# A change to a kernel

A Trainium2 kernel in raw Bass. Each change is traced through the code before it is run; then its result is given, and at the end why.

## The inputs

From the reference program:

~~~python
D_MODEL = 1024
BATCH = 1
SEQ = 512
DEPTH = 1
GRID_W = 64
CTX_LEN = 256
SSD_HEADS = 8
SSD_HEAD_DIM = 64
SSD_INNER = SSD_HEADS * SSD_HEAD_DIM
SSD_STATE = 64
SSD_GROUPS = 2
SSD_CONV = 5
SSD_XBC = SSD_INNER + 2 * SSD_GROUPS * SSD_STATE
SSD_COLS = SSD_INNER + SSD_XBC + 2 * SSD_HEADS
HG_HEADS = 4
HG_DK = 128
HG_DV = 128
HG_INNER = HG_HEADS * HG_DV
HG_COLS = 5 * HG_INNER
D_MIX = SSD_INNER + HG_INNER
IN_COLS = SSD_COLS + HG_COLS
CHUNK = 64
N_EXPERTS = 32
TOP_K = 4
D_FF = D_MODEL
SWIGLU_ALPHA = 1.702
SWIGLU_LIMIT = 7.0
MOE_BLOCK = 128
EPS = 1e-6
kernel_name = 'hybrid_ssd_hgrn2_moe_diffusion_block'
_drawn_inputs = setup_inputs
def setup_inputs(seed: int = 0) -> dict:
    key = jax.random.key(seed)
    ks = jax.random.split(key, 26)
    f32 = jnp.float32
    nrm = lambda k, shape, s: jax.random.normal(k, shape, f32) * s
    dt0 = jnp.exp(jax.random.uniform(ks[10], (DEPTH, 2, SSD_HEADS), f32, math.log(1e-3), math.log(1e-1)))
    return {
        'x': nrm(ks[0], (BATCH, SEQ, D_MODEL), 1.0),
        'c': nrm(ks[1], (BATCH, D_MODEL), 1.0),
        'ctx': nrm(ks[2], (BATCH, CTX_LEN, D_MODEL), 1.0),
        'c_ctx': nrm(ks[3], (D_MODEL,), 1.0),
        'ada_w': nrm(ks[4], (DEPTH, D_MODEL, 6 * D_MODEL), 0.5 * D_MODEL ** -0.5),
        'ada_b': nrm(ks[5], (DEPTH, 6 * D_MODEL), 0.02),
        'mix_pre_norm': 1.0 + nrm(ks[6], (DEPTH, D_MODEL), 0.02),
        'mix_post_norm': 1.0 + nrm(ks[7], (DEPTH, D_MODEL), 0.02),
        'w_in': nrm(ks[8], (DEPTH, D_MODEL, IN_COLS), D_MODEL ** -0.5),
        'w_out': nrm(ks[9], (DEPTH, D_MIX, D_MODEL), D_MIX ** -0.5),
        'ssd_conv_w': nrm(ks[11], (DEPTH, SSD_CONV, SSD_XBC), SSD_CONV ** -0.5),
        'ssd_conv_b': nrm(ks[12], (DEPTH, SSD_XBC), 0.02),
        'ssd_dt_bias': dt0 + jnp.log(-jnp.expm1(-dt0)),
        'ssd_a_log': jnp.log(jax.random.uniform(ks[13], (DEPTH, 2, SSD_HEADS), f32, 1.0, 16.0)),
        'ssd_d': 1.0 + nrm(ks[14], (DEPTH, SSD_HEADS), 0.1),
        'ssd_norm': 1.0 + nrm(ks[15], (DEPTH, SSD_INNER), 0.02),
        'hg_lb': 1.0 + nrm(ks[16], (DEPTH + 1, 2, HG_INNER), 0.1),
        'hg_norm': 1.0 + nrm(ks[17], (DEPTH, HG_INNER), 0.02),
        'ffn_pre_norm': 1.0 + nrm(ks[18], (DEPTH, D_MODEL), 0.02),
        'ffn_post_norm': 1.0 + nrm(ks[19], (DEPTH, D_MODEL), 0.02),
        'router_w': nrm(ks[20], (DEPTH, D_MODEL, N_EXPERTS), D_MODEL ** -0.5),
        'router_b': nrm(ks[21], (DEPTH, N_EXPERTS), 0.01),
        'moe_w1': nrm(ks[22], (DEPTH, N_EXPERTS, D_MODEL, 2 * D_FF), D_MODEL ** -0.5),
        'moe_b1': nrm(ks[23], (DEPTH, N_EXPERTS, 2 * D_FF), 0.02),
        'moe_w2': nrm(ks[24], (DEPTH, N_EXPERTS, D_FF, D_MODEL), D_FF ** -0.5),
        'moe_b2': nrm(ks[25], (DEPTH, N_EXPERTS, D_MODEL), 0.02),
    }
def setup_inputs(seed=0):
    import zlib
    import numpy as np
    out = dict(_drawn_inputs(seed))
    spreads = {}
    factors = {'ctx': 5.511,
     'c_ctx': 6.275,
     'mix_pre_norm': 2.938,
     'mix_post_norm': 3.113,
     'ssd_conv_b': 3.393,
     'ssd_norm': 4.904,
     'hg_lb': 8.0,
     'hg_norm': 5.884,
     'ffn_post_norm': 25.707,
     'router_b': 4.283,
     'moe_b1': 8.0,
     'moe_b2': 8.0,
     'ssd_d': 2.751}
    for name, (base, spread) in spreads.items():
        noise = np.random.default_rng([zlib.crc32(name.encode()), seed]).standard_normal(out[name].shape)
        drawn = base * np.exp(spread * noise) if base else spread * noise
        out[name] = __import__('jax').numpy.asarray(drawn.astype(out[name].dtype))
    for name, factor in factors.items():
        out[name] = (out[name] * factor).astype(out[name].dtype)
    return out
~~~

## The kernel

This version passes the check below. Parts that the changes do not touch are left out, as marked.

~~~python
from contextlib import ExitStack
import numpy as np
import concourse.bass as bass
from concourse import mybir
F32 = mybir.dt.float32
BF16 = mybir.dt.bfloat16
F16 = mybir.dt.float16
U32 = mybir.dt.uint32
ALU = mybir.AluOpType
ACT = mybir.ActivationFunctionType
AX = mybir.AxisListType.X
P = 128
D = 1024
KD = D // P
SEQ, CTX = 512, 256
GRID_W = 64
ROWS = SEQ // GRID_W
NL, NCX = SEQ // P, CTX // P
NT = NL + NCX
# ... lines 20 to 134 left out
def program(nc, x, ctx_in, cols, rows, w_ada, w_in, w_out, w_rt, w1, w2, bb, cf_in, cu_in, rc_in, out):
    with ExitStack() as es:
# ... lines 137 to 158 left out
        dts = sb("dts", [P, 5, NT, 16])
# ... lines 160 to 182 left out
        lac = at(CXR0, 2048, "p (d c n) -> p d c n", d=2, c=NCX)
        kc = at(CXR0 + 2048, 2048, "p (d c n) -> p d c n", d=2, c=NCX)
        cv = at(CXR0, 6 * CW, "p (m n) -> p m n", m=6)
        qT = at(QV0, 2048, "p (h t) -> p h t", h=HH)
        vv = at(QV0 + 2048, 3072, "p (c n) -> p c n", c=NT)
# ... lines 188 to 195 left out
        xt = at(S0, 6144, "p (b n) -> p b n", b=NT)
# ... lines 197 to 201 left out
        dtT = at(T0 + 3072, NT * P)
# ... lines 203 to 206 left out
        xs = at(S0, 3072, "p (t n) -> p t n", t=NT)
        Bt = at(S0 + 3072, 768, "p (t n) -> p t n", t=NT)
# ... lines 209 to 312 left out
        STEPS = [(0, 0), (0, 1), (1, 0), (1, 1)] + [s for t in range(NL - 1) for s in ((0, NCX + t), (1, NT - 1 - t))]
# ... lines 314 to 323 left out
        def _(sp):
# ... lines 325 to 351 left out
            for b in range(NT // 2):
# ... lines 353 to 358 left out
            sp.wait_ge(sem("x_turned"), 2 * NT)
# ... lines 360 to 464 left out
                nc.sync.dma_start(out[c * P:(c + 1) * P, :], fo[:, c]).then_inc(sem("out_done"), 16)
            sp.wait_ge(sem("out_done"), 16 * NL)
        @block.tensor
        def _(pe):
            mm = nc.tensor.matmul
            tp = nc.tensor.transpose
            def unit(u):
                name, j = u
                i = AT[group(u)]
                if i < 4:
                    pe.wait_ge(sem(f"ada_in{i}"), 16)
                else:
                    pe.wait_ge(sem(f"w_in{ROOM[group(u)]}"), 16 * ROUND[group(u)])
                if name.startswith("out"):
                    pe.wait_ge(sem("mix_read"), NL + j + 1)
                if name.startswith("out") and j:
                    pe.wait_ge(sem("x1_ready"), j)
                elif FREED[u] >= 0:
                    pe.wait_ge(sem("unit_read"), FREED[u] + 1)
                if name == "ada":
                    l = j % 4
                    b = ps[BANK[u]]
                    w = adaw[:, l] if j < 4 else Wk[ROOM[u]]
                    for k in range(2):
                        for g in range(4):
                            last = mm(b[32 * g:32 * g + 32, :], sc[:, 2 * l + k, :], w[:, k, g * 512:(g + 1) * 512],
                                      start=2 * l + k == 0, stop=2 * l + k == KD - 1)
                    last.then_inc(sem("unit_done"), 1)
                    return
                if u == ("dt", 0):
                    pe.wait_ge(sem("hn_mod"), 1)
                w, b = W[ROOM[group(u)]], ps[BANK[u]]
                if name == "dt":
                    for k in range(KD):
                        g = slice(32 * (k // 2), 32 * (k // 2) + 32)
                        mm(b[g, :], w[:, k, 240:272], hN[:, k, :], start=k % 2 == 0, stop=k % 2 == 1)
                        last = mm(ps[6][g, 0:CTX], w[:, k, 240:272], hT[:, k, 0:CTX], start=k % 2 == 0, stop=k % 2 == 1)
                    last.then_inc(sem("unit_done"), 1)
                    return
                if name == "ds":
                    pe.wait_ge(sem("unit_read"), NU["dt", 0] + 1)
                    for t in range(NT):
                        last = mm(b[:, t * 16:(t + 1) * 16], dtT[:, t * P:(t + 1) * P], quad[:, 16:32], start=True, stop=True)
                    last.then_inc(sem("unit_done"), 1)
                    return
                for k in range(KD):
                    if u == ("q", 0):
                        pe.wait_ge(sem("h_mod"), k + 1)
                    if name in ("ff", "fb", "v", "g"):
                        a = CTX + j * P if j < NL else (j - NL) * P
                        lhs = hT[:, k, a:a + P]
                        o, rhs = b, w[:, k, :]
                    elif name == "z":
                        o, lhs, rhs = b, hN[:, k, j * P:(j + 1) * P], w[:, k, :]
                    elif name == "q":
                        o, lhs, rhs = b, w[:, k, j * P:(j + 1) * P], hT[:, k, CTX:CTX + SEQ]
                    elif name in ("xl", "bl", "cl"):
                        a = dict(x=j * P, b=0, c=P)[name[0]]
                        o, lhs, rhs = b, w[:, k, a:a + P], hN[:, k, :]
                    elif name in ("xc", "bc"):
                        a = dict(x=j * P, b=0)[name[0]]
                        o, lhs, rhs = b[:, 0:CTX], w[:, k, a:a + P], hT[:, k, 0:CTX]
                    else:
                        o, lhs, rhs = b, mixT[:, k, j * P:(j + 1) * P], w[:, k, :]
                    last = mm(o, lhs, rhs, start=k == 0, stop=k == KD - 1)
                last.then_inc(sem("unit_done"), 1)
            def ada_turn():
                pe.wait_ge(sem("unit_read"), 4)
                for m in range(4):
                    last = tp(ps[3][:, m * P:(m + 1) * P], arow[:, m * P:(m + 1) * P], ident)
                last.then_inc(sem("arow_turned"), 1)
            pe.wait_ge(sem("consts_in"), 32)
            def turn_x(t):
                pe.wait_ge(sem("x_normed"), t + 1)
                for h in range(2):
                    n = 2 * t + h
                    if n >= 2:
                        pe.wait_ge(sem("h_read"), n - 1)
                    if n - 2 >= 2 * NCX:
                        pe.wait_ge(sem("hp_read"), n - 1 - 2 * NCX)
# ... lines 545 to 554 stand in the diff
                unit(u)
            lv = 0
            def sums(c):
                pe.wait_ge(sem("la_ready"), c + 1)
                if c:
                    pe.wait_ge(sem("hu_read"), HSUM[c])
                for d in range(2):
                    for h in range(HH):
                        sl = slice(h * HD, (h + 1) * HD)
                        last = mm(ps[3 + d][:, sl], la[:, d, c, sl], (le, ge)[d], start=True, stop=True)
                    last.then_inc(sem("g_done"), 1)
            sums(0)
            for c in range(NL):
                if c:
                    pe.wait_ge(sem("level_read"), 8 * c)
                for d in range(2):
                    for h in range(HH):
                        last = tp(ps[5 + d][:, h * P:(h + 1) * P], kk[:, d, c, h * HD:(h + 1) * HD], ident)
                    last.then_inc(sem("kt_done"), 1)
                pe.wait_ge(sem("kt_read"), 2 * (c + 1))
                for L in range(8):
                    pe.wait_ge(sem("level_ready"), lv + 1)
                    if lv >= 2:
                        pe.wait_ge(sem("level_read"), lv - 1)
                    for h in range(HH):
                        rhs = EE[:, lv % 2, 0, h, :] if L < 7 else qT[:, h, c * P:(c + 1) * P]
                        last = mm(ps[5 + lv % 2][:, h * P:(h + 1) * P], EE[:, lv % 2, 1, h, :], rhs, start=True, stop=True)
                    last.then_inc(sem("level_done"), 1)
                    lv += 1
                    if L == 0:
                        pe.wait_ge(sem("g_copied"), 2 * (c + 1))
                        pe.wait_ge(sem("g_read"), 2 * (c + 1))
                        for d in HDIRS[c]:
                            mm(ps[3 + d], (gt, lt)[d], la[:, d, c, :], start=True, stop=True).then_inc(sem("hd_done"), 1)
                    if (c, L) in FILL:
                        unit(FILL[c, L])
                    if L == 3:
                        pe.wait_ge(sem("unit_read"), NU["v", c] + 1)
                        pe.wait_ge(sem("hkw"), HSUM[c + 1])
                        for d in HDIRS[c]:
                            for h in range(HH):
                                sl = slice(h * HD, (h + 1) * HD)
                                last = mm(ps[3 + d][:, sl], tk[:, d, sl], vv[:, c, sl], start=True, stop=True)
                            last.then_inc(sem("hu_done"), 1)
                    if L == 5 and c + 1 < NL:
                        sums(c + 1)
                pe.wait_ge(sem("level_read"), lv)
                if c:
                    pe.wait_ge(sem("ho_read"), c)
                for h in range(HH):
                    sl = slice(h * HD, (h + 1) * HD)
                    last = mm(ps[7][:, sl], scr[:, h, :], vv[:, c, sl], start=True, stop=True)
                last.then_inc(sem("ho_done"), 1)
            pe.wait_ge(sem("la_ready"), NL + 1)
            pe.wait_ge(sem("hu_read"), HSUM[NL])
            back = list(BACK1)
            n = HSUM[NL]
            for d in range(2):
                for t in range(NCX):
                    pe.wait_ge(sem("hd_exp"), n)
                    far = 1 - t if t == d else None
                    last = mm(ps[3], (gt, lt)[d], lac[:, d, t, :], start=True, stop=far is None)
                    if far is not None:
                        last = mm(ps[3], ones, lac[:, d, far, :], start=False, stop=True)
                    last.then_inc(sem("hd_done"), 1)
                    n += 1
                    unit(back.pop(0))
                pe.wait_ge(sem("hkw"), n)
                for h in range(HH):
                    sl = slice(h * HD, (h + 1) * HD)
                    for t in range(NCX):
                        last = mm(ps[4 + d][:, sl], kc[:, d, t, sl], vv[:, NL + t, sl], start=t == 0, stop=t == NCX - 1)
                last.then_inc(sem("hctx_done"), 1)
            unit(back.pop(0))
            pe.wait_ge(sem("o_sum"), 1)
            pe.wait_ge(sem("ho_read"), NL)
            pe.wait_ge(sem("unit_read"), NU["ds", 0] + 1)
            for c in range(NL):
                if c >= 2:
                    pe.wait_ge(sem("o_sum"), c)
# ... lines 635 to 644 left out
            for d in range(2):
# ... lines 646 to 648 left out
                mm(ps[7][:, 256 + 32 * d:288 + 32 * d].rearrange("p (c n) -> p c n", n=8), (le, ge)[d], LG[:, NCX:, sl],
                   start=True, stop=True)
            mm(ps[7][:, 128:192].rearrange("p (c n) -> p c n", n=16), ones, LG[:, NCX:, :], start=True, stop=True)\
              .then_inc(sem("sdec_done"), 1)
            pe.wait_ge(sem("cv_ready"), 6)
            for t in range(NT):
                o = CX0 + t * P if t < NCX else (t - NCX) * P
# ... lines 656 to 675 left out
            pe.wait_ge(sem("xs_read"), NT)
# ... lines 677 to 699 left out
            def decays(m):
# ... lines 701 to 704 left out
                for d in range(2):
                    mm(ps[4 + d].rearrange("p (h t) -> p h t", h=HH), nidb, (gtb, ltb)[d].unsqueeze(1).to_broadcast([P, HH, P]),
                       start=True, stop=False)
                    for h in range(4):
                        a = 8 * d + 4 * g + h
                        last = mm(ps[4 + d][:, h * P:(h + 1) * P], LG[:, NCX + c, a:a + 1].to_broadcast([P, P]), (le, ge)[d],
# ... lines 711 to 715 left out
            def scores(m):
# ... lines 717 to 725 left out
                for h in range(4 * g, 4 * g + 4):
                    hs = slice(h * 64, (h + 1) * 64)
                    last = mm(ps[6][:, hs], ES[:, g, 0, h % 4, :], xs[:, NCX + c, hs], start=True, stop=True)
# ... lines 729 to 1076 left out
                pe.wait_ge(sem("act_ready"), n(4, 4))
                if more:
                    pe.wait_ge(sem("idx_ready"), n(2, 4))
                turn_act(7, 2)
                pe.wait_ge(sem("aT_ready"), n(4, 4))
                for s in range(2, 4):
                    if s % 2 == 0:
                        landed(8 + s // 2, n(32, 32))
                    down_light(s)
            for i in range(N_HEAVY):
                n = pair(i)
                do_heavy(n, SMALLS[i], i + 1 == N_HEAVY, i == 0)
                if SMALLS[i]:
                    do_small(n, rselS if SMALLS[i + 1] else rselL)
                else:
                    do_light(n)
            with pe.Fori(0, mids) as i:
                n = pair(i, N_HEAVY)
                do_mid(n)
                do_light(n)
            n = pair(mids, N_HEAVY)
            do_mid(n, False)
            do_light(n, False)
            pe.wait_ge(sem("gates_ready"), 2)
            pe.wait_ge(sem("placed_kept"), 1)
            pe.wait_ge(sem("y_ready"), n(2, 3))
            for c in range(NL):
                mm(ps[4 + c], picked[64:128, c * P:(c + 1) * P], yv[64:128, 0:512], start=True, stop=True).then_inc(sem("last_added"), 1)
                mm(ps[c], picked[0:64, c * P:(c + 1) * P], yv[0:64, 0:512], start=True, stop=False)
                pe.wait_ge(sem(f"fin_in{c}"), 16)
                for k in range(TOPK):
                    last = mm(ps[c], dg[:, c, k, :], fin[c][:, k, 0:512], start=False, stop=k == TOPK - 1)
                last.then_inc(sem("rows_summed"), 1)
        @block.scalar
        def _(act):
            A = nc.scalar.activation
            done = chained(act)
            act.wait_ge(sem("consts_in"), 32)
            act.wait_ge(sem("mod_ready"), 1)
            A(sc[:, :, 0:2], colv[:, CC["c"]].rearrange("p (k s) -> p k s", s=2), ACT.Silu).then_inc(sem("sc_ready"), 1)
            def read(u):
                name, j = u
                act.wait_ge(sem("unit_done"), NU[u] + 1)
                b = ps[BANK[u]]
                if name == "ada":
                    if j % 4 != 3:
                        if NU[u]:
                            act.wait_ge(sem("unit_read"), NU[u])
                        act.sem_inc(sem("unit_read"), 1)
                        return
                    if j > 3:
                        act.wait_ge(sem("arow_turned"), 1)
                    if j > 7:
                        act.wait_ge(sem("ada_out"), 16 * 4)
                    i = A(arow[:], b, ACT.Copy)
                elif name in ("ff", "fb"):
                    d = int(name == "fb")
                    i = A(kk[:, d, j, :] if j < NL else kc[:, d, j - NL, :], b, ACT.Sigmoid)
                elif name == "q":
                    i = A(qT[:, j, :], b, ACT.Silu)
                elif name == "v":
                    i = A(vv[:, j, :], b, ACT.Copy)
                elif name in ("xl", "bl", "cl", "xc", "bc"):
                    m = dict(x=j, b=4, c=5)[name[0]]
                    if CONVS.index(m) >= 2:
                        act.wait_ge(sem("conv_done"), CONVS.index(m) - 1)
                    else:
                        act.wait_ge(sem("raw_zeroed"), 1)
                    i = A(raw[:, m % 2, 2:2 + SEQ], b, ACT.Copy) if name[1] == "l" else \
                        A(raw[:, m % 2, 6 + SEQ:6 + SEQ + CTX], b[:, 0:CTX], ACT.Copy)
                elif name == "dt":
                    A(dtT[:, CTX:NT * P], b, ACT.Copy)
                    i = A(dtT[:, 0:CTX], ps[6][:, 0:CTX], ACT.Copy)
                elif name == "ds":
                    i = A(dts[:, 0].rearrange("p t n -> p (t n)"), b[:, 0:NT * 16], ACT.Copy)
                elif name == "g":
                    i = A(gg[:, j, :], b, ACT.Silu)
                else:
                    i = A(zz[:, j, :], b, ACT.Silu)
                i.then_inc(sem("unit_read"), 1)
# ... lines 1157 to 1162 stand in the diff
                for h in range(2):
                    n, c = 2 * t + h, t - NCX
                    act.wait_ge(sem("h_read"), n + 1)
                    to = hT[:, 4 * h:4 * h + 4, CTX:CTX + SEQ].rearrange("p k (g r) -> p k r g", r=ROWS)
                    src = ps[5 + n % 2].rearrange("p (k r g) -> p k r g", k=4, r=2)
                    for r in range(2):
# ... lines 1169 to 1180 stand in the diff
            act.wait_ge(sem("h_read"), 2 * NT)
            for k in range(KD):
                last = A(hN[:, k, :], hN[:, k, :], ACT.Identity, bias=mcol[:, k, 0:1], scale=Am[:, k, 0:1])
            last.then_inc(sem("hn_mod"), 1)
            act.wait_ge(sem("mod_ready"), 3)
            A(lbr.rearrange("p d n -> p (d n)"), lbraw[:, 0:1024], ACT.Sigmoid).then_inc(sem("sc_ready"), 1)
            for u in HEAD:
                read(u)
            def log_decay(c):
                act.wait_ge(sem("f_ready"), 2 * (c + 1))
                A(la[:, :, c, :], la[:, :, c, :], ACT.Ln).then_inc(sem("la_ready"), 1)
            def sums(c):
                if c:
                    act.wait_ge(sem("e_sub"), 7 * c)
                for d in range(2):
                    act.wait_ge(sem("g_done"), 2 * c + d + 1)
                    A(Gs[:, d].rearrange("p h t -> p (h t)"), ps[3 + d], ACT.Copy).then_inc(sem("g_copied"), 1)
            def level(c, L):
                act.wait_ge(sem("e_sub"), 7 * c + L + 1)
                e = EE[:, (8 * c + L) % 2].rearrange("p w h t -> p (w h t)")
                A(e, e, ACT.Exp).then_inc(sem("e_exp"), 1)
            log_decay(0)
            act.wait_ge(sem("bias_stored"), 48)
            sums(0)
            level(0, 0)
            for c in range(NL):
                if c:
                    act.wait_ge(sem("hu_done"), HSUM[c])
                for d in range(2):
                    A(eG[:, d].rearrange("p h t -> p (h t)"), ps[3 + d], ACT.Exp).then_inc(sem("g_read"), 1)
                for L in range(8):
                    if L + 1 < 7:
                        level(c, L + 1)
                    for f in range(7):
                        if (c, f) in FILL and FREAD[f] == L:
                            read(FILL[c, f])
                    if L == 2:
                        act.wait_ge(sem("heq"), 2 * (c + 1))
                        for d in HDIRS[c]:
                            act.wait_ge(sem("hd_done"), HSUM[c] + HDIRS[c].index(d) + 1)
                            A(tk[:, d, :], ps[3 + d], ACT.Exp).then_inc(sem("hd_exp"), 1)
                    if L == 3 and c + 1 < NL:
                        log_decay(c + 1)
                    if L == 4:
                        for d in HDIRS[c]:
                            act.wait_ge(sem("hu_done"), HSUM[c] + HDIRS[c].index(d) + 1)
                            A(kk[:, d, c, :], ps[3 + d], ACT.Copy).then_inc(sem("hu_read"), 1)
                if c + 1 < NL:
                    sums(c + 1)
                    level(c + 1, 0)
                act.wait_ge(sem("ho_done"), c + 1)
                A(vv[:, c, :], ps[7], ACT.Copy).then_inc(sem("ho_read"), 1)
            act.wait_ge(sem("f_ready"), 2 * NT)
            A(lac, lac, ACT.Ln).then_inc(sem("la_ready"), 1)
            back = list(BACK1)
            n = HSUM[NL]
            for m in range(2 * NCX):
                if m >= 2:
                    act.wait_ge(sem("hkw"), n - 1)
                act.wait_ge(sem("hd_done"), n + 1)
                A(tk[:, n % 2, :], ps[3], ACT.Exp).then_inc(sem("hd_exp"), 1)
                n += 1
                read(back.pop(0))
            t3 = dts[:, 3]
            act.wait_ge(sem("dt_ready"), 1)
            done(A(t3, t3, ACT.Exp, scale=-1.0), "dt_log")
            done(A(t3, t3, ACT.Ln, bias=1.0), "dt_log")
            A(eal[:], row["alog"], ACT.Exp).then_inc(sem("dt_log"), 1)
            def smooth(j):
                act.wait_ge(sem("conv_done"), j + 1)
                A(cv[:, CONVS[j]], cv[:, CONVS[j]], ACT.Silu).then_inc(sem("cv_ready"), 1)
            for m in range(4):
                while back[0] != ("xl", m):
                    read(back.pop(0))
                read(back.pop(0))
                read(back.pop(0))
                smooth(m)
            read(back.pop(0))
            smooth(4)
            smooth(5)
# ... lines 1261 to 1295 left out
            def square_rows(c):
# ... lines 1297 to 1301 left out
                act.wait_ge(sem("r_ms"), NT + 2 * c + 1)
# ... lines 1303 to 1305 left out
                act.wait_ge(sem("r_ms"), NT + 2 * c + 2)
# ... lines 1307 to 1383 left out
                gate_light(n(4, 3))
                keep_light(0, n(4, 3))
                if more:
                    act.wait_ge(sem("xg_turned"), n(3, 4))
                    spread_heavy(0)
                gate_light(n(4, 4))
                if not more:
                    A(ss[:, 2, 7:8], ones[:, 0:1], ACT.Sqrt)
                keep_light(1, n(4, 4))
                if more:
                    act.wait_ge(sem("xg_turned"), n(3, 5))
                    spread_heavy(1)
                act.wait_ge(sem("down"), n(8, 8))
                act.wait_ge(sem("heavy_moved"), n(1, 2))
                A(yv[:, 0:512], ps[4], ACT.Copy).then_inc(sem("y_ready"), 1)
            def do_small(n):
                gate_light(n(4, 4), 2)
                act.wait_ge(sem("act_turned"), n(4, 5))
                A(aTL[:, :, 0:SMALL].rearrange("p (g j) t -> p g j t", g=4),
                  ps[6][:, 0:256].rearrange("p (j g t) -> p g j t", j=2, g=4), ACT.Copy).then_inc(sem("aT_ready"), 2)
                for h in range(2):
                    act.wait_ge(sem("xg_turned"), n(3, 4 + h))
                    spread_heavy(h)
                act.wait_ge(sem("down"), n(8, 8))
                act.wait_ge(sem("heavy_moved"), n(1, 2))
                A(yv[:, 0:256], ps[4][:, 0:256], ACT.Copy).then_inc(sem("y_ready"), 1)
            for i in range(N_HEAVY):
                n = pair(i)
                for hf in range(2):
                    gate_heavy(n(4, hf + 1))
                    keep_heavy(hf, n(4, hf + 1))
                see_light(n)
                keep_y(n)
                if SMALLS[i]:
                    do_small(n)
                else:
                    do_light(n)
            with act.Fori(0, mids) as i:
                n = pair(i, N_HEAVY)
                gate_light(n(4, 1))
                see_light(n)
                keep_mid(n(4, 1))
                gate_heavy(n(4, 2))
                keep_rest(n(4, 2))
                keep_y(n, 768)
                do_light(n)
            n = pair(mids, N_HEAVY)
            gate_light(n(4, 1))
            see_light(n)
            keep_mid(n(4, 1))
            gate_heavy(n(4, 2))
            keep_rest(n(4, 2))
            act.wait_ge(sem("placed_turned"), 1)
            A(picked, ps[3], ACT.Copy).then_inc(sem("placed_kept"), 1)
            keep_y(n, 768)
            do_light(n, False)
            for c in range(NL):
                act.wait_ge(sem("f_sum"), c + 1)
                A(junk3[:, 512:D], fo[:, c, 512:D], ACT.Square, accum_out=ss[:, 0, 4 + c:5 + c])
                act.wait_ge(sem("rows_summed"), NL + c + 2)
                done(A(junk3[:, 0:512], ps[c], ACT.Square, accum_out=ss[:, 0, c:c + 1]), "r_sq")
                act.wait_ge(sem("r_ms"), NT + 2 * NL + c + 1)
                A(ss[:, 2, c:c + 1], ss[:, 1, c:c + 1], ACT.Sqrt, scale=1.0 / D).then_inc(sem("r_rt"), 1)
        @block.vector
        def _(v):
            tt, ts, stt, cp = nc.vector.tensor_tensor, nc.vector.tensor_scalar, nc.vector.scalar_tensor_tensor, nc.vector.tensor_copy
            done = chained(v)
            def mean(s, col, width, count):
                v.wait_ge(sem(f"{s}_sq"), count)
                done(ts(ss[:, 1, col], ss[:, 0, col], 1.0 / width, EPS, ALU.mult, ALU.add), f"{s}_ms")
                v.wait_ge(sem(f"{s}_rt"), count)
                done(nc.vector.reciprocal(ss[:, 1, col], ss[:, 2, col]), "v_chain")
            done(v.memset(sc[:], 0.0), "mod_ready")
            v.memset(ones3[:], 1.0)
            def norm_x(t):
                mean("r", slice(t, t + 1), D, t + 1)
                done(ts(xt[:, t, :], xt[:, t, :], ss[:, 1, t:t + 1], None, ALU.mult), "x_normed")
            def store_x(t):
                for h in range(2):
                    v.wait_ge(sem("x_turned"), 2 * t + h + 1)
                    ks = slice(4 * h, 4 * h + 4)
                    to = hT[:, ks, t * P:(t + 1) * P] if t < NCX else hN[:, ks, (t - NCX) * P:(t - NCX + 1) * P]
                    done(cp(to, ps[5 + (2 * t + h) % 2].rearrange("p (k t) -> p k t", k=4)), "h_read")
            for t in range(NT + 1):
                if t < NT:
                    norm_x(t)
                if t:
                    store_x(t - 1)
            v.wait_ge(sem("arow_turned"), 1)
            done(tt(mcol[:].rearrange("p (g m) s -> p g m s", g=4),
                    ps[3].rearrange("p (m g z) -> p g m z", m=4, g=4)[:, :, :, 0:2],
                    colv[:, CC["adb"]][:, 0:16].rearrange("p (g m) -> p g m", g=4).unsqueeze(3).to_broadcast([P, 4, 4, 2]), ALU.add), "v_chain")
            v.wait_ge(sem("consts_in"), 32)
            done(stt(Am[:], mcol[:, 8:16, :], 1.0, heads(colv[:, CC["mpre"]], 2), ALU.add, ALU.mult), "mod_ready")
            v.wait_ge(sem("hp_read"), 2 * NL)
            for k in range(KD):
                for s, o in ((1, hT[:, k, 0:CTX]), (0, hT[:, k, CTX:CTX + SEQ])):
                    last = ts(o, o, Am[:, k, s:s + 1], mcol[:, k, s:s + 1], ALU.mult, ALU.add)
                last.then_inc(sem("h_mod"), 1)
            v.wait_ge(sem("rows_in"), 16)
            done(tt(lbraw[:, 0:1024], lbraw[:, 0:1024], lbraw[:, 1024:2048], ALU.subtract), "mod_ready")
            v.wait_ge(sem("sc_ready"), 2)
            done(ts(oml, lbr, -1.0, 1.0, ALU.mult, ALU.add), "v_chain")
            def split_bias(n):
                b, r = bsrc[0:NE, :], n // 2
                if n == 0:
                    v.wait_ge(sem("bias_src"), 16)
                if n % 2 == 0:
                    done(cp(bparts[0:NE, r, :], b), "bias_split")
                else:
                    done(tt(b, b, bparts[0:NE, r, :], ALU.subtract), "bias_split")
            for n in range(5):
                split_bias(n)
            def forget(u):
                d, j = int(u[0] == "fb"), u[1]
                v.wait_ge(sem("unit_read"), NU[u] + 1)
                kd, ld = (kk[:, d, j], la[:, d, j]) if j < NL else (kc[:, d, j - NL], lac[:, d, j - NL])
                done(tt(ld, kd, oml[:, d], ALU.mult), "v_chain")
                done(tt(ld, ld, lbr[:, d], ALU.add), "v_chain")
                done(ts(kd, ld, -1.0, 1.0, ALU.mult, ALU.add), "f_ready")
            for u in HEAD:
                if u[0] == "q":
                    v.wait_ge(sem("unit_read"), NU[u] + 1)
                    done(ts(qT[:, u[1]], qT[:, u[1]], HD ** -0.5, None, ALU.mult), "v_chain")
                else:
                    forget(u)
            v.wait_ge(sem("post_in"), 32)
            done(nc.vector.tensor_reduce(quad[:], ident.rearrange("p (g j) -> p j g", g=4), AX, ALU.add), "v_chain")
            lv = 0
            def conv(m):
                cw, cb = colv[:, CC["cw"]], colv[:, CC["cb"]]
                r = raw[:, m % 2]
                done(ts(cv[:, m, :], r[:, 0:CW], cw[:, 5 * m:5 * m + 1], cb[:, m:m + 1], ALU.mult, ALU.add), "v_chain")
                for k in range(1, TAPS):
                    done(stt(cv[:, m, :], r[:, k:k + CW], cw[:, 5 * m + k:5 * m + k + 1], cv[:, m, :], ALU.mult, ALU.add),
                         "conv_done" if k == TAPS - 1 else "v_chain")
            for c in range(NL):
                cs = slice(c * P, (c + 1) * P)
                def halves(t, s):
                    w = t.rearrange("p h (b w s) -> p (h b) w s", w=2, s=s)
                    return w[:, :, 0, :], w[:, :, 1, :]
                def subtract(L, lv):
                    s = LEVELS[L]
                    if lv >= 2:
                        v.wait_ge(sem("level_done"), lv - 1)
                    gfl, gfr = halves(Gs[:, 0], s)
                    gbl, gbr = halves(Gs[:, 1], s)
                    ql, qr = halves(EE[:, lv % 2, 0], s)
                    kl, kr = halves(EE[:, lv % 2, 1], s)
                    sh = list(gfl.shape)
                    mf, mb = gfl[:, :, s - 1:s].to_broadcast(sh), gbr[:, :, 0:1].to_broadcast(sh)
                    tt(qr, gfr, mf, ALU.subtract)
                    tt(ql, gbl, mb, ALU.subtract)
                    tt(kl, mf, gfl, ALU.subtract)
                    tt(kr, mb, gbr, ALU.subtract).then_inc(sem("e_sub"), 1)
                def multiply(L, lv):
                    s = LEVELS[L]
                    v.wait_ge(sem("e_exp"), 7 * c + L + 1)
                    kl, kr = halves(EE[:, lv % 2, 1], s)
                    fl, _ = halves(kT[:, 0], s)
                    _, br = halves(kT[:, 1], s)
                    tt(EE[:, lv % 2, 0], EE[:, lv % 2, 0], qT[:, :, cs], ALU.mult)
                    tt(kl, kl, fl, ALU.mult)
                    tt(kr, kr, br, ALU.mult).then_inc(sem("level_ready"), 1)
                def keep(L, lv):
                    v.wait_ge(sem("level_done"), lv + 1)
                    src = ps[5 + lv % 2].rearrange("p (h t) -> p h t", h=HH)
                    if L == 0:
                        ins = cp(scr, src)
                    else:
                        ins = nc.vector.copy_predicated(scr, cu[:, L - 1, :].unsqueeze(1).to_broadcast([P, HH, P]), src)
# ... lines 1555 to 1595 left out
            for d in range(2):
                for t in range(NCX):
# ... lines 1598 to 1602 left out
            done(tt(r0, r0, row["dtb"].unsqueeze(1).to_broadcast([P, NT, 16]), ALU.add), "v_chain")
# ... lines 1604 to 1619 left out
            for j, m in enumerate(CONVS):
                v.wait_ge(sem("unit_read"), NU[{4: ("bc", 0), 5: ("cl", 0)}.get(m, ("xc", m))] + 1)
                conv(m)
                if j == 1:
                    v.wait_ge(sem("dt_log"), 3)
                    done(tt(dt_, dt_, t3, ALU.add), "dt_ready")
                    done(stt(lg_, dt_, -1.0, eal[:].unsqueeze(1).to_broadcast([P, NT, 16]), ALU.mult, ALU.mult), "dt_ready")
                    done(ts(r0, dt_, 1e-37, None, ALU.max), "dt_ready")
            for t in range(NT):
# ... lines 1629 to 1634 left out
            done(tt(tot[:, 1], r0[:, NCX:], tot[:, 1], ALU.subtract), "dt_ready")
# ... lines 1636 to 1667 left out
            for n, (d, t) in enumerate(STEPS):
# ... lines 1669 to 1675 left out
                else:
                    c = t - NCX
# ... lines 1678 to 1711 left out
            def finish_y(c):
                y = ys[:, c % 2]
                done(tt(split(yt), split(xs[:, NCX + c]), heads(row["dsk"]), ALU.mult), "v_chain")
# ... lines 1715 to 1731 left out
            def add_rows(c):
                n = NT + 2 * c + 1
# ... lines 1734 to 1965 left out
            for c in range(NL + 1):
# ... lines 1967 to 1973 left out
                if c:
                    n, o = NT + 2 * NL + c, fo[:, c - 1]
# ... lines 1976 to 2086 left out
~~~

## The check

Each version is built for the chip and then run in the instruction-level simulator with its race detector on. The run must end, and the outputs must be finite and agree with the reference within bounds. A version can fail by a data race, a semaphore race, a deadlock, NaN or inf, wrong values, a read of memory that it has not written, or a refusal by the build. The simulator fills memory that was never written with NaN and refuses most reads of bytes that still belong to an earlier tile. The race detector takes semaphore waits and drains, with what follows from them, as order. Queue order serves between TensorE's matmuls and transposes, except in the row-tile case below; on another engine it does not order a compute instruction's write after an earlier compute instruction's read, whatever the distance. It also counts as data races, when nothing orders them, two engines on one PSUM bank and 32-partition quadrant, reads included; two matmuls from different row tiles of one tiling mode into one bank and quadrant; and two Pool instructions in which different Q7 cores both read or both write the same 16 partitions, the cores being counted from each operand's start partition. A wait on an engine's compute instruction covers its earlier compute instructions. Most reads of SBUF or PSUM bytes last written under another tensor's name are refused, padding included.

## Change 1, to the kernel above

~~~diff
--- before.py
+++ after.py
@@ -545,10 +545,11 @@
                     for m in range(4):
                         last = tp(ps[5 + n % 2][:, m * P:(m + 1) * P], xt[:, t, (4 * h + m) * P:(4 * h + m + 1) * P], ident)
                     last.then_inc(sem("x_turned"), 1)
-            for t in range(NT):
+            for t in range(NCX):
                 turn_x(t)
             pe.wait_ge(sem("sc_ready"), 1)
             for l in range(4):
+                turn_x(NCX + l)
                 unit(("ada", l))
             ada_turn()
             for u in HEAD:
@@ -1157,6 +1158,7 @@
             def square_x(t):
                 act.wait_ge(sem(f"x_in{t // 2}"), 16)
                 done(A(junk, xt[:, t, :], ACT.Square, accum_out=ss[:, 0, t:t + 1]), "r_sq")
+            def root_x(t):
                 act.wait_ge(sem("r_ms"), t + 1)
                 A(ss[:, 2, t:t + 1], ss[:, 1, t:t + 1], ACT.Sqrt).then_inc(sem("r_rt"), 1)
             def order_x(t):
@@ -1169,12 +1171,12 @@
                         last = A(to[:, :, 2 * c + r, :], src[:, :, r, :], ACT.Copy)
                     last.then_inc(sem("hp_read"), 1)
             square_x(0)
-            square_x(1)
+            for t in range(1, NT):
+                square_x(t)
+                root_x(t - 1)
+            root_x(NT - 1)
             for t in range(NCX, NT):
-                square_x(t)
-                if t > NCX:
-                    order_x(t - 1)
-            order_x(NT - 1)
+                order_x(t)
             for l in range(4):
                 read(("ada", l))
             act.wait_ge(sem("mod_ready"), 2)
~~~

### Trace

1. Hunks in order.
   - PE: `turn_x` runs for t = 0, 1 only before `sc_ready`; t = 2..5 go into the ada loop as `turn_x(NCX + l)` ahead of `unit(("ada", l))`. Touches ps[5], ps[6], the ada bank, `x_normed`, `h_read`, `hp_read`, `x_turned`.
   - ACT: `square_x` is split; the `r_ms` wait and the Sqrt become `root_x(t)`. Touches ss, `r_sq`, `r_ms`, `r_rt`.
   - ACT: squares and roots for t = 0..5 run first, with each root one trip behind. All four `order_x` calls follow. Touches `h_read`, `hp_read`, hT and ps[5], ps[6].

2. Constants: NT = 6, NCX = 2, NL = 4. New ACT order: sq0, sq1, root0, sq2, root1, sq3, root2, sq4, root3, sq5, root4, root5, order2, order3, order4, order5, then `read(("ada", l))`.

3. Does splitting the square and root starve VectorE? `norm_x(t)` calls `mean`, which waits `r_sq` ≥ t+1, posts `r_ms`, waits `r_rt` ≥ t+1, then takes the reciprocal. At t = 0, sq0 gives `r_sq` 1, VectorE posts `r_ms` 1, and root0 needs only sq1 ahead of it on ACT. sq1 waits just `x_in0`, plus whatever `chained` adds. The first trips run.

4. VectorE order, from `for t in range(NT + 1)`: norm0; norm1, store0; norm2, store1; norm3, store2; norm4, store3; norm5, store4; store5. So `r_ms` 6 is posted in norm5, and norm5 stands after store3 in VectorE's stream.

5. What does store3 need? `v.wait_ge(sem("x_turned"), 2 * t + h + 1)` with t = 3, h = 0 asks for 7. The seventh increment is PE's `turn_x(3)`, h = 0, n = 6.

6. What does `turn_x(3)` wait for at n = 6? It needs `x_normed` 4, given by norm3. It needs `h_read` ≥ 5, given by the first half of store2. Because n - 2 = 4 ≥ 2 * NCX = 4, it also needs `hp_read` ≥ n - 1 - 4 = 1.

7. Who gives `hp_read` 1? The line `last.then_inc(sem("hp_read"), 1)` is in `order_x`, whose first call is order2. VectorE's wait for `2 * NL` = 8 agrees with four calls of two halves, so these are all of its increments in the printed lines. order2's own wait, `h_read` ≥ 5, is satisfied by store2.

8. order2 now stands after root5 on ACT. root5 runs `act.wait_ge(sem("r_ms"), 6)`. That value comes from norm5, which by step 4 stands behind store3. The chain closes: store3 waits for turn_x(3), which waits for order2, which waits behind root5, which waits for norm5, which waits behind store3. Each engine's stream is walked in order, so a wait ahead of root5 cannot be bypassed by order2.

9. Could an earlier value break the ring? `r_ms` stands at 5 after norm4, and norm4 does complete: sq5 needs only its input, then root4 waits `r_ms` 5 and gives `r_rt` 5. So ACT reaches root5 and stops there, VectorE stops at store3, and PE stops at n = 6, which lies at l = 1, after `unit(("ada", 0))`. In the earlier order, order2 came after sq3, whose embedded root needed only `r_ms` 4, from norm3, ahead of store2; that had no ring.

10. Remaining places. `turn_x(2)`, n = 4 and 5: n - 2 is 2 and 3, so no `hp_read` wait; `h_read` 3 and 4 come from store1. It passes. `sc_ready` 1 comes from the Silu at the head of the ACT stream, so that wait does not join the ring.

11. Do the interleaved transposes disturb the ada accumulation? They write ps[5] and ps[6]; the ada bank is in `BANK`, left out. `start` is set only for l = 0, k = 0, so a different bank would keep its sums. The value of `FREED` for ada units is also left out; if it asked `unit_read` of a previous ada unit, that would be a further stall, since ACT reads ada after order5. The ring in step 8 needs neither.

12. Data order before the stop: the root for t writes ss[:, 2, t] after `r_ms` t+1, and the reciprocal reads it after `r_rt`. Nothing there is unordered in the printed lines. No new operand shape or memory appears.

13. Weighing: the ring of step 8 contains only fixed counts and program order, so it holds on every schedule. No unordered access was found ahead of it. The forecast is that PE, ACT and VectorE stop for ever with `x_turned` at 6, `hp_read` at 0 and `r_ms` at 5.

Verdict before the run: it deadlocks (chance of passing: 2 in 100).

### Result

The version deadlocked.

~~~text
DeadlockException: Deadlock detected!
simulate(): machine quiescent with 26 timeline(s) still parked — deadlock:
  core 0 I-3784: parked on SemWait { wait: SyncWait { sync_type: semaphore, id: 222, ant_name: Some("r_ms"), wait_mode: sem_ge_imm, wait_value: Some(6), wait_reg: None }, receive_overhead_ns: 8 }
  core 0 I-452: parked on SemWait { wait: SyncWait { sync_type: semaphore, id: 158, ant_name: Some("hp_read"), wait_mode: sem_ge_imm, wait_value: Some(1), wait_reg: None }, receive_overhead_ns: 29 }
[cut]
~~~

## Trying a fix

Step 8 found this ring. I-3784's `r_ms` 6 is the wait of `root_x(5)`; I-452's `hp_read` 1 is that of `turn_x(3)` at n = 6. The message is cut thereafter. A repair must put `order_x(NCX)` ahead of `root_x(NT - 1)`; the other orders can stay behind it.

~~~diff
--- before.py
+++ after.py
@@ -1175,6 +1175,7 @@
                 square_x(t)
                 root_x(t - 1)
+            order_x(NCX)
             root_x(NT - 1)
-            for t in range(NCX, NT):
+            for t in range(NCX + 1, NT):
                 order_x(t)
             for l in range(4):
~~~

`order_x(2)` needs `h_read` 5 and 6 from `store_x(2)`, ahead of norm4. It gives `hp_read` 1 and 2, so `turn_x(3)`, `store_x(3)` and norm5 run and `r_ms` reaches 6. `turn_x(4)` and `turn_x(5)` then follow orders 3 and 4. Counts stay at 8. The remaining risk is left out: `FREED` or the loads of ada units 1 to 3 could stall PE between turns, which seems unlikely. Chance of passing: 86 in 100.

The patched version passed the check.

The run confirms that moving `order_x(NCX)` alone cures the ring; the patched version was not run on a chip. The patch gives up the change's placing of one of the four orders behind all roots. "A repair must put `order_x(NCX)` ahead" is too strong: the ring also has a link in VectorE's own order, `store_x(3)` before `norm_x(5)`. The forecast's word on `FREED` and the ada loads was a guess at left-out lines; the simulator met no stall there.

## Why change 1 failed

The deciding rule is that each engine meets its waits in program order, so a wait hoisted ahead of other work holds that work back too. Before the change, order2 stood behind no root later than that of `square_x(3)`, whose `r_ms` 4 is posted by norm3, ahead of `store_x(2)`. A chip would hang too; the Trainium skill's hang-debugging page names unsatisfiable semaphore waits as a cause.

The trace in hindsight. Step 8 decided it, resting on the counts of steps 5 to 7, which hold on a recount. Step 11 rested on left-out lines, `BANK` and `FREED`. The failing run shows that PE got past `unit(("ada", 0))`, so no `FREED` wait stopped that unit. The passing run of the patched version, with the same PE code, shows that the later ada units do not stall either in the simulator. The trace named no second fault, and the runs showed none.

To carry over. When waits are hoisted ahead of other work on one engine, follow each hoisted wait to its poster and check, in every engine's program order, whether that poster stands behind something that needs, directly or through other waits, the work now delayed.
